# Two-layer transformer with gated attention and product-key expert feed-forward

A Trainium2 kernel in raw Bass, and a series of changes to it. Each change is traced through the code, then its result is given.

Two layers over 256 tokens run as four stages, one per layer and 128-token tile, and the scalar, tensor and vector engines walk the same `SCHEDULE`. A stage's front pieces do normalisation, projections, attention, output projection and the top-16 expert choice; its 16 units then each handle `RING` = 8 experts per token, interleaved with front pieces of the next stage. For a unit the gpsimd queue gathers rows of `down` and `up` by index, the vector engine forms dot products with `h_ffn`, and the scalar engine applies Gelu. The product with `gates` passes through `w_next` and `w_now` into scaled identities `diags`, which the tensor engine multiplies with `up_rows` into two PSUM accumulators. Counting semaphores such as `dots_done`, `gelu_done`, `w_ready`, `diag_ready` and `up_done` order the engines.

## The inputs

The reference program's inputs, by name, type and shape:

~~~text
x: float32 [1, 256, 1024]
attn_norm: float32 [2, 1024]
ffn_norm: float32 [2, 1024]
ev_w_in: float32 [1, 1024, 3592]
ev_forget_bias: float32 [1, 8]
ev_q_norm_a: float32 [1, 64]
ev_k_norm_a: float32 [1, 64]
ev_q_norm_b: float32 [1, 64]
ev_k_norm_b: float32 [1, 64]
ev_w_out: float32 [1, 1024, 1024]
od_w_in: float32 [1, 1024, 1280]
od_q_norm: float32 [1, 64]
od_k_norm: float32 [1, 64]
od_sinks: float32 [1, 16]
od_w_out: float32 [1, 1024, 1024]
peer_w_query: float32 [2, 1024, 1024]
peer_sub_keys: float32 [2, 8, 2, 128, 64]
peer_down: float32 [2, 16384, 1024]
peer_up: float32 [2, 16384, 1024]
~~~

## The kernel

This version passes the check below. Parts that the changes do not touch are left out, as marked.

~~~python
from contextlib import ExitStack
import concourse.bass as bass
from concourse import mybir
ALU = mybir.AluOpType
ACT = mybir.ActivationFunctionType
F32 = mybir.dt.float32
BF16 = mybir.dt.bfloat16
U32 = mybir.dt.uint32
AX_X = mybir.AxisListType.X
P = 128
D = 1024
KT = D // P
HD = 64
HEADS = 16
EPS = 1e-6
NEG_INF = -1e30
BIG = 3.0e38
SCALE = HD ** -0.5
ROT = 8
CW = 512
PH = 8
TK = 16
NK = 128
EXPERTS = NK * NK
STAGES = [(0, 0), (0, 1), (1, 0), (1, 1)]
RING = 8
DIAGS = RING
WSLOTS = 2
AUGW = HD + 2
C_ID, C_M0, C_TRI, C_ONES, C_M1, C_COS, C_SIN, C_IOTA, C_EPS, C_END = 0, 128, 384, 512, 640, 896, 912, 928, 944, 945
CHUNKS = [[(CW * c, CW) for c in range(7)] + [(7 * CW, 8)], [(0, CW), (CW, CW), (2 * CW, 256)]]
UNITS = PH * TK // RING
PIECE_CHUNKS = [{"proj0": (0, 1), "proj1": (2, 3, 4), "proj2": (5, 6, 7)},
                {"proj0": (0,), "proj1": (1,), "proj2": (2,)}]
FRONT = ["proj0", "proj1", "proj2", "heads", "attn0", "attn1", "attn2", "attn3", "out", "ffn",
         "topk0", "topk1", "topk2", "topk3"]
def schedule():
    steps = [("front", 0, p) for p in FRONT[:11]] + [("first dots",)]
    for s in range(4):
        steps.append(("open", s))
        if s == 0:
            pieces = [[(0, "topk1")], [(0, "topk2")], [(0, "topk3"), (1, "proj0")], [(1, "proj1")],
                      [(1, "proj2")], [(1, "heads")], [(1, "attn0")], [(1, "attn1")], [(1, "attn2")],
                      [(1, "attn3"), (1, "out")], [(1, "ffn"), (1, "topk0")], [(1, "topk1")],
                      [(1, "topk2"), (1, "topk3")]]
            ends = [0, 1, 2, 3, 4, 5, 6, 7, 8, 10, 12, 13, 14]
        elif s < 3:
            pieces = [[(s + 1, p) for p in FRONT[2 * i:2 * i + 2]] for i in range(7)]
            ends = [2, 4, 6, 8, 10, 12, 14]
        else:
            pieces, ends = [], []
        at = 0
        for end, ps in zip(ends, pieces):
            if end > at:
                steps.append(("units", s, at, end))
            steps += [("front", f, p) for f, p in ps]
            at = end
        steps += [("units", s, at, UNITS - 1), ("close", s)]
    return steps
SCHEDULE = schedule()
def q_head(layer, j):
    return j if layer == 1 or j < 8 else 16 + j - 8
def k_head(layer, j):
    return 16 + j // 8 if layer == 1 else 8 + j if j < 8 else 24 + j - 8
def k_rows(layer, j):
    return HD if layer == 1 or j < 8 else AUGW
class Banks:
    def __init__(self, full, free, tensors, uses):
        self.full, self.free, self.tensors = full, free, tensors
        self.number = {u: n for n, u in enumerate(uses)}
    def bank(self, use):
        return self.tensors[self.number[use] % 2]
    def freed(self, use):
        return self.free[self.number[use] % 2]
    def wait_room(self, eng, use):
        n = self.number[use]
        if n >= 2:
            eng.wait_ge(self.free[n % 2], n // 2)
    def wait_full(self, eng, use):
        eng.wait_ge(self.full, self.number[use] + 1)
    def wait_evacuated(self, eng, use):
        n = self.number[use]
        eng.wait_ge(self.free[n % 2], n // 2 + 1)
def build(nc, x_in, consts, attn_norm, ffn_norm, w_in0, fbias, head_gains0, w_out0, w_in1,
          head_gains1, sinks, w_out1, w_query, keys_t, down, up, out):
    ctx = ExitStack()
    with ctx:
        def sb(name, shape, dt=F32):
            return ctx.enter_context(nc.sbuf_tensor(name, shape, dt))
        def sem(name):
            return ctx.enter_context(nc.semaphore(name))
# ... lines 92 to 111 left out
        queries = raw[:, D:2 * D]
        aug = sb("aug", [P, 32, AUGW])
        onehot = aug[:, :, :].rearrange("p a b -> p (a b)")[:, 0:2 * TK * TK]
        q_t = sb("q_t", [AUGW, HEADS, P])
        k_t = sb("k_t", [AUGW, HEADS, 2 * P])
        v = sb("v", [P, 2, D])
        gate = sb("gate", [P, CW])
        probs = sb("probs", [P, 2, 2 * P])
        probs_t = sb("probs_t", [P, 2, 2 * P])
        ids = sb("ids", [P, 4 * PH * TK], U32)
        gates = sb("gates", [P, 4 * PH * TK])
        down_ids = sb("down_ids", [P, 2, RING], U32)
        up_ids = sb("up_ids", [P, 2, RING], U32)
        dots = sb("dots", [P, RING])
        gelus = sb("gelus", [P, RING])
        w_next = sb("w_next", [P, RING])
        w_now = sb("w_now", [P, RING])
        g_heads = [sb("g_heads0", [P, 4, HD]), sb("g_heads1", [P, 2, HD])]
        sink = sb("sink", [P, HEADS])
        f_bias = sb("f_bias", [P, 8])
        sumsq = sb("sumsq", [P, 1])
        rms = sb("rms", [P, 1])
        rstd = sb("rstd", [P, 1])
        head_ss = sb("head_ss", [P, 32])
        rope_tmp = raw[:, 0:4 * 18 * ROT].rearrange("p (a h r) -> p a h r", a=4, h=18)
        fz = sb("fz", [P, 4, 8])
        log_f = sb("log_f", [P, 2, 8])
        neg_max = sb("neg_max", [P, HEADS])
        row_sum = sb("row_sum", [P, HEADS])
        sink_e = sb("sink_e", [P, HEADS])
        neg_sink = sb("neg_sink", [P, HEADS])
# ... lines 143 to 154 left out
        def bank(name):
            return ctx.enter_context(nc.psum_tensor(name, [P, CW], F32))
# ... lines 157 to 201 left out
        def chunk_cols(use):
            kind, s, c = use
            return CHUNKS[STAGES[s][0]][c] if kind == "proj" else (CW * c, CW)
        def chunk_source(use):
            kind, s, c = use
            l = STAGES[s][0]
            a, w = chunk_cols(use)
            m = {"proj": (w_in0, w_in1), "out": (w_out0, w_out1), "wq": (w_query[0], w_query[1])}[kind][l]
            return m[:, a:a + w].rearrange("(kt p) n -> p kt n", p=P)
        def qk_group(s, g):
            l = STAGES[s][0]
            if g < 4:
                return [(q_head(l, j), j, k_rows(l, j)) for j in range(4 * g, 4 * g + 4)]
            if l == 0:
                return [(k_head(l, j), j, k_rows(l, j)) for j in range(4 * (g - 4), 4 * (g - 4) + 4)]
            return [(16 + i, i, HD) for i in range(2)]
        def v_cols(l, j):
            return slice(HD * j, HD * j + HD) if l == 0 else slice(HD * (j // 8), HD * (j // 8) + HD)
        def wait_residual(eng, s):
            for c in range(2):
                mm.wait_evacuated(eng, ("out", s, c))
        block = ctx.enter_context(nc.Block())
        @block.sync
        def _(sp):
            sp.dma_start(x[:, 0, :], x_in[0:P, :]).then_inc(x_in_sem[0], 16)
            sp.dma_start(cst[:, :], consts).then_inc(consts_in, 16)
            def layer_gains(l):
                sp.dma_start(gain_attn[:, :], attn_norm[l].partition_broadcast(P)).then_inc(norms_in, 16)
                sp.dma_start(gain_ffn[:, :], ffn_norm[l].partition_broadcast(P)).then_inc(norms_in, 16)
                sp.dma_start(keys[:, :, :], keys_t[:, l]).then_inc(keys_in, 16)
            layer_gains(0)
            sp.dma_start(g_heads[0][:, :, :], head_gains0.partition_broadcast(P)).then_inc(consts_in, 16)
            sp.dma_start(g_heads[1][:, :, :], head_gains1.partition_broadcast(P)).then_inc(consts_in, 16)
            sp.dma_start(sink[:, :], sinks.partition_broadcast(P)).then_inc(consts_in, 16)
            sp.dma_start(f_bias[:, :], fbias.partition_broadcast(P)).then_inc(consts_in, 16)
            for n, use in enumerate(chunk_list):
                if use == ("proj", 2, 0):
                    sp.wait_ge(h2_ready, 2)
                    mm.wait_full(sp, ("sc", 1, 3))
                    layer_gains(1)
                if n >= WSLOTS:
                    mm.wait_full(sp, chunk_list[n - WSLOTS])
                w = chunk_cols(use)[1]
                sp.dma_start(weights[:, n % WSLOTS, :, 0:w], chunk_source(use)).then_inc(weights_in[n % WSLOTS], 16)
                if n == 1:
                    sp.dma_start(x[:, 1, :], x_in[P:2 * P, :]).then_inc(x_in_sem[1], 16)
            for t in range(2):
                sp.wait_ge(x_out_ready, 2 * (2 + t) + 2)
                sp.dma_start(out[t * P:(t + 1) * P, :], x[:, t, :]).then_inc(out_written, 16)
            sp.wait_ge(out_written, 32)
        @block.gpsimd
        def _(pool):
            def gather(table, rows, id_column, k, landed):
                pool.indirect_dma_start(
                    out=rows[:, k, :], out_offset=None, in_=table,
                    in_offset=bass.IndirectOffsetOnAxis(ap=id_column, axis=0)).then_inc(landed[k], 16)
            def slot(n, k, parity, table, rows, ids_now, staged, used, landed):
                if not (isinstance(n, int) and n <= 0):
                    pool.wait_ge(used, RING * n + k + 1 - RING)
                    pool.sem_inc(slots_claimed, 1)
                if k == 0:
                    nc.gpsimd.tensor_copy(ids_now[:, parity, :], ids[:, bass.ds(RING * n, RING)]).then_inc(staged, 1)
                    pool.wait_ge(staged, n + 1)
                    pool.sem_inc(slots_claimed, 1)
                gather(table, rows, ids_now[:, parity, k:k + 1], k, landed)
            def down_slot(n, k, parity):
                slot(n, k, parity, down, down_rows, down_ids, down_staged, dots_done, down_in)
            def up_slot(n, k, parity):
                slot(n, k, parity, up, up_rows, up_ids, up_staged, up_done, up_in)
            def head(g, last=False):
                for half in range(2):
                    n = 2 * g + half
                    down_too = not (last and half == 1)
                    if half == 1 and down_too:
                        pool.wait_ge(ids_ready, g + 2)
                    for k in range(RING):
                        if down_too:
                            down_slot(n + 1, k, 1 - half)
                        up_slot(n, k, half)
            pool.wait_ge(ids_ready, 1)
            for k in range(RING):
                down_slot(0, k, 0)
            head(0)
            with pool.Fori(1, 4 * PH - 1) as g:
                head(g)
            head(4 * PH - 1, last=True)
        @block.scalar
        def _(act):
            def evacuate(banks, use, dst, src):
                banks.wait_full(act, use)
                nc.scalar.copy(dst, src).then_inc(banks.freed(use), 1)
            def transposed(kind, s):
                for i in range(2):
                    evacuate(tp, (kind, s, i), act_t[:, 4 * i:4 * i + 4, :],
                             tp.bank((kind, s, i))[:, :].rearrange("p (a b) -> p a b", a=4))
            def front(s, piece):
                l, t = STAGES[s]
                nkeys = (t + 1) * P
                if piece == "proj0":
                    if l == 0:
                        act.wait_ge(x_in_sem[t], 16)
                    else:
                        act.wait_ge(x_out_ready, 2 * (s - 2) + 2)
                    if s:
                        act.wait_ge(ids_ready, PH * s)
                    nc.scalar.activation(h_attn, x[:, t, :], ACT.Square, accum_out=sumsq[:, :]).then_inc(ss1_ready, 1)
                    act.wait_ge(ss1_ready, s + 1)
                    nc.scalar.activation(rms[:, :], sumsq[:, :], ACT.Sqrt, scale=1.0 / D, bias=eps).then_inc(rms1_ready, 1)
                    if s:
                        mm.wait_full(act, ("wq", s - 1, 1))
                    transposed("h1", s)
                if piece in PIECE_CHUNKS[l]:
                    for c in PIECE_CHUNKS[l][piece]:
                        use = ("proj", s, c)
                        b = mm.bank(use)
                        if l == 0:
# ... lines 318 to 323 left out
                            elif c == 6:
                                mm.wait_full(act, use)
                                nc.scalar.activation(gate[:, :], b[:, :], ACT.Exp, scale=-1.0).then_inc(mm.freed(use), 1)
                        elif c < 2:
                            evacuate(mm, use, raw[:, CW * c:CW * c + CW], b[:, :])
                        else:
                            mm.wait_full(act, use)
                            nc.scalar.copy(raw[:, 2 * CW:2 * CW + P], b[:, 0:P])
                            nc.scalar.copy(v[:, t, 0:P], b[:, P:2 * P]).then_inc(mm.freed(use), 1)
                elif piece == "heads":
                    nh = 32 if l == 0 else 18
                    for c in range(len(CHUNKS[l]) - (1 if l == 0 else 0)):
                        mm.wait_evacuated(act, ("proj", s, c))
                    nc.scalar.activation(aug[:, 0:nh, 0:HD], raw[:, 0:nh * HD].rearrange("p (h d) -> p h d", d=HD),
                                         ACT.Square).then_inc(squares_ready, 1)
                    act.wait_ge(head_ss_ready, s + 1)
                    nc.scalar.activation(head_ss[:, 0:nh], head_ss[:, 0:nh], ACT.Sqrt, scale=1.0 / HD,
                                         bias=eps).then_inc(head_rms_ready, 1)
                    if l == 0:
                        act.wait_ge(fz_ready, s + 1)
                        nc.scalar.activation(fz[:, 2, :], fz[:, 1, :], ACT.Exp).then_inc(fe_ready, 1)
                        act.wait_ge(fe_ready, s + 1)
                        nc.scalar.activation(fz[:, 3, :], fz[:, 2, :], ACT.Ln, bias=1.0).then_inc(fln_ready, 1)
                    for g in range(8 if l == 0 else 5):
# ... lines 348 to 354 left out
                elif piece.startswith("attn"):
                    first = 4 * int(piece[4])
                    def transposed_probs(j):
                        if j >= 2 or s:
                            act.wait_ge(pv_done, HEADS * s + j - 1)
                        evacuate(tp, ("PT", s, j), probs_t[:, j % 2, 0:nkeys], tp.bank(("PT", s, j))[:, 0:nkeys])
                    for j in range(first, first + 4):
                        mm.wait_evacuated(act, ("S", s, j))
                        nc.scalar.activation(probs[:, j % 2, 0:nkeys], probs[:, j % 2, 0:nkeys], ACT.Exp,
                                             scale=-1.0, bias=neg_max[:, j:j + 1],
# ... lines 365 to 367 left out
                        if l == 1 and j % 8 == 7:
                            i = j // 8
                            act.wait_ge(sink_in_ready, 2 * t + i + 1)
                            nc.scalar.activation(sink_e[:, 8 * i:8 * i + 8], sink_e[:, 8 * i:8 * i + 8],
                                                 ACT.Exp).then_inc(sink_e_ready, 1)
                    transposed_probs(first + 3)
                elif piece == "out":
                    mm.wait_full(act, ("proj", s, len(CHUNKS[l]) - 1))
                    transposed("att", s)
                elif piece == "ffn":
                    wait_residual(act, s)
                    nc.scalar.activation(queries, x[:, t, :], ACT.Square, accum_out=sumsq[:, :]).then_inc(ss2_ready, 1)
                    act.wait_ge(ss2_ready, s + 1)
                    nc.scalar.activation(rms[:, :], sumsq[:, :], ACT.Sqrt, scale=1.0 / D, bias=eps).then_inc(rms2_ready, 1)
                    mm.wait_full(act, ("out", s, 1))
                    transposed("h2", s)
                    for c in range(2):
                        evacuate(mm, ("wq", s, c), queries[:, CW * c:CW * c + CW], mm.bank(("wq", s, c))[:, :])
                    for g in range(4):
                        evacuate(tp, ("pq", s, g), q_t[0:HD, 4 * g:4 * g + 4, :],
                                 tp.bank(("pq", s, g))[0:HD, :].rearrange("p (a b) -> p a b", a=4))
                elif piece.startswith("topk"):
                    b = int(piece[4])
                    pair = best_v[:, 2 * b:2 * b + 2, :]
                    act.wait_ge(best_ready, 4 * s + b + 1)
                    nc.scalar.activation(pair, pair, ACT.Exp).then_inc(gexp_ready, 1)
            def gelu(u):
                act.wait_ge(dots_done, RING * (u + 1))
                nc.scalar.activation(gelus[:, :], dots[:, :], ACT.Gelu).then_inc(gelu_done, 1)
            def unit(u, with_down=True):
                act.wait_ge(w_ready, u + 1)
                nc.scalar.copy(w_now[:, :], w_next[:, :]).then_inc(w_taken, 1)
                act.wait_ge(w_taken, u + 1)
                for k in range(RING):
                    if not (isinstance(u, int) and RING * u + k + 1 - DIAGS <= 0):
                        act.wait_ge(up_done, RING * u + k + 1 - DIAGS)
                    nc.scalar.activation(diags[:, k, :], ident, ACT.Copy, scale=w_now[:, k:k + 1]).then_inc(diag_ready, 1)
                if with_down:
                    gelu(u + 1)
            act.wait_ge(consts_in, 5 * 16)
            for step in SCHEDULE:
                if step[0] == "front":
                    front(*step[1:])
                elif step[0] == "first dots":
                    gelu(0)
                elif step[0] == "units":
                    s, a, b = step[1:]
                    a, b = UNITS * s + a, UNITS * s + b
                    if a == 0:
                        unit(0)
                        a = 1
                    if b - a > 1:
                        with act.Fori(a, b) as u:
                            unit(u)
                    elif b > a:
                        unit(a)
                elif step[0] == "close":
                    s = step[1]
                    unit(UNITS * s + UNITS - 1, with_down=s < 3)
                    act.wait_ge(up_done, PH * TK * (s + 1))
                    for c in range(2):
                        nc.scalar.copy(x[:, STAGES[s][1], CW * c:CW * c + CW], acc[c][:, :]).then_inc(x_out_ready, 1)
        @block.tensor
        def _(pe):
            def transposes(kind, s, src):
                for i in range(2):
                    use = (kind, s, i)
                    tp.wait_room(pe, use)
                    for k in range(4):
                        last = nc.tensor.transpose(tp.bank(use)[:, k * P:(k + 1) * P],
                                                   src[:, (4 * i + k) * P:(4 * i + k + 1) * P], ident)
                    last.then_inc(tp_full, 1)
            def project(use):
                n = chunk_no[use]
                w = chunk_cols(use)[1]
                pe.wait_ge(weights_in[n % WSLOTS], 16 * (n // WSLOTS + 1))
                mm.wait_room(pe, use)
                for k in range(KT):
                    last = nc.tensor.matmul(mm.bank(use)[:, 0:w], act_t[:, k, :], weights[:, n % WSLOTS, k, 0:w],
                                            start=(k == 0), stop=(k == KT - 1))
                last.then_inc(mm_full, 1)
            def key_scores(s, g):
                use = ("sc", s, g)
                tp.wait_evacuated(pe, ("pq", s, g))
                mm.wait_room(pe, use)
                for i in range(4):
                    last = nc.tensor.matmul(mm.bank(use)[:, i * NK:(i + 1) * NK], q_t[0:HD, 4 * g + i, :],
                                            keys[:, 4 * g + i, :], start=True, stop=True)
                last.then_inc(mm_full, 1)
            def front(s, piece):
                l, t = STAGES[s]
# ... lines 459 to 467 left out
                elif piece == "heads":
                    if l == 0:
# ... lines 470 to 474 left out
                        nc.tensor.matmul(mm.bank(use)[:, 0:8], tri, log_f[:, t, :], start=(t == 0),
                                         stop=True).then_inc(mm_full, 1)
                    pe.wait_ge(aug_ready, s + 1)
                    for g in range(8 if l == 0 else 5):
                        use = ("qk", s, g)
                        tp.wait_room(pe, use)
                        for i, (place, _, rows) in enumerate(qk_group(s, g)):
                            last = nc.tensor.transpose(tp.bank(use)[0:rows, i * P:(i + 1) * P], aug[:, place, 0:rows], ident)
                        last.then_inc(tp_full, 1)
                elif piece.startswith("attn"):
                    first = 4 * int(piece[4])
                    for g in range(8 if l == 0 else 5):
                        tp.wait_evacuated(pe, ("qk", s, g))
                    def scores(j):
                        use = ("S", s, j)
                        rows = k_rows(l, j)
                        mm.wait_room(pe, use)
                        kj = j if l == 0 else j // 8
                        nc.tensor.matmul(mm.bank(use)[:, 0:nkeys], q_t[0:rows, j, :], k_t[0:rows, kj, 0:nkeys],
                                         start=True, stop=True).then_inc(mm_full, 1)
                    def values(j):
                        use = ("PT", s, j)
                        tp.wait_evacuated(pe, use)
                        if j % 8 == 0 and s:
                            pe.wait_ge(o_free, 2 * (s - 1) + j // 8 + 1)
                        o = o_banks[j // 8][:, (j % 8) * HD:(j % 8 + 1) * HD]
                        for i in range(t + 1):
                            last = nc.tensor.matmul(o, probs_t[:, j % 2, i * P:(i + 1) * P], v[:, i, v_cols(l, j)],
                                                    start=(i == 0), stop=(i == t))
                        last.then_inc(pv_done, 1)
                    scores(first)
                    scores(first + 1)
                    for j in range(first, first + 4):
# ... lines 508 to 510 left out
                        for i in range(t + 1):
                            last = nc.tensor.transpose(tp.bank(use)[:, i * P:(i + 1) * P],
                                                       probs[:, j % 2, i * P:(i + 1) * P], ident)
                        last.then_inc(tp_full, 1)
                        if j + 2 < first + 4:
                            scores(j + 2)
# ... lines 517 to 528 left out
                elif piece == "ffn":
# ... lines 530 to 537 left out
                    for g in range(4):
                        use = ("pq", s, g)
                        tp.wait_room(pe, use)
                        for i in range(4):
                            last = nc.tensor.transpose(tp.bank(use)[0:HD, i * P:(i + 1) * P],
                                                       queries[:, (4 * g + i) * HD:(4 * g + i + 1) * HD], ident)
                        last.then_inc(tp_full, 1)
                    pe.wait_ge(keys_in, 16 * (l + 1))
                    for g in range(2):
# ... lines 547 to 549 left out
            def residual(s):
                wait_residual(pe, s)
                if s:
                    pe.wait_ge(x_out_ready, 2 * s)
                for c in range(2):
                    nc.tensor.matmul(acc[c][:, :], ident, x[:, STAGES[s][1], CW * c:CW * c + CW], start=True, stop=False,
                                     skip_group_check=True)
            def unit(u, last=False):
                for k in range(RING):
                    pe.wait_ge(diag_ready, RING * u + k + 1)
                    pe.wait_ge(up_in[k], 16 * (u + 1))
                    for c in range(2):
                        ins = nc.tensor.matmul(acc[c][:, :], diags[:, k, :], up_rows[:, k, CW * c:CW * c + CW],
                                               start=False, stop=(last and k == RING - 1), skip_group_check=True)
                    ins.then_inc(up_done, 1)
            pe.wait_ge(consts_in, 5 * 16)
            for step in SCHEDULE:
                if step[0] == "front":
                    front(*step[1:])
                elif step[0] == "open":
                    residual(step[1])
                elif step[0] == "units":
                    s, a, b = step[1:]
                    a, b = UNITS * s + a, UNITS * s + b
                    if b - a > 1:
                        with pe.Fori(a, b) as u:
                            unit(u)
                    else:
                        unit(a)
                elif step[0] == "close":
                    unit(UNITS * step[1] + UNITS - 1, last=True)
        @block.vector
        def _(dve):
            steps = [0]
            def tick(ins):
                steps[0] += 1
                return ins.then_inc(dve_step, 1)
            def settle():
                dve.wait_ge(dve_step, steps[0])
            def link(ins):
                tick(ins)
                settle()
            def norm(x_t, gain, dst):
                link(nc.vector.reciprocal(rstd[:, :], rms[:, :]))
                return nc.vector.scalar_tensor_tensor(dst, x_t, rstd[:, 0:1], gain[:, :], ALU.mult, ALU.mult)
            def top16(values, place_v, place_i, scratch):
                link(nc.vector.max(place_v[:, 0:8], values))
                tick(nc.vector.max_index(place_i[:, 0:8], place_v[:, 0:8], values))
                link(nc.vector.match_replace(scratch, place_v[:, 0:8], values, -BIG))
                link(nc.vector.max(place_v[:, 8:16], scratch))
                return nc.vector.max_index(place_i[:, 8:16], place_v[:, 8:16], scratch)
            def front(s, piece):
                l, t = STAGES[s]
                nkeys = (t + 1) * P
                if piece == "proj0":
                    dve.wait_ge(rms1_ready, s + 1)
                    dve.wait_ge(norms_in, 32 * (l + 1))
                    norm(x[:, t, :], gain_attn, h_attn).then_inc(h1_ready, 1)
                elif piece == "heads":
                    if l == 0:
                        use = ("proj", s, 7)
                        mm.wait_full(dve, use)
                        ins = nc.vector.tensor_tensor(fz[:, 0, :], mm.bank(use)[:, 0:8], f_bias[:, :], ALU.add)
                        ins.then_inc(mm.freed(use), 1)
                        mm.wait_evacuated(dve, use)
                        link(nc.vector.tensor_scalar(fz[:, 1, :], fz[:, 0, :], -1.0, None, ALU.mult))
                        nc.vector.tensor_tensor(fz[:, 1, :], fz[:, 0, :], fz[:, 1, :], ALU.min).then_inc(fz_ready, 1)
                        link(nc.vector.tensor_scalar(fz[:, 0, :], fz[:, 0, :], 0.0, None, ALU.min))
                    nh = 32 if l == 0 else 18
                    dve.wait_ge(squares_ready, s + 1)
                    nc.vector.tensor_reduce(head_ss[:, 0:nh], aug[:, 0:nh, 0:HD], AX_X, ALU.add).then_inc(head_ss_ready, 1)
                    dve.wait_ge(head_rms_ready, s + 1)
                    link(nc.vector.reciprocal(head_ss[:, 0:nh], head_ss[:, 0:nh]))
                    link(nc.vector.tensor_tensor(
# ... lines 624 to 643 left out
                    if l == 0:
                        dve.wait_ge(fln_ready, s + 1)
                        nc.vector.tensor_tensor(log_f[:, t, :], fz[:, 0, :], fz[:, 3, :], ALU.subtract).then_inc(log_f_ready, 1)
                        use = ("F", s)
                        mm.wait_full(dve, use)
                        f = mm.bank(use)[:, 0:8].unsqueeze(2)
                        nc.vector.tensor_copy(aug[:, 16:24, HD:HD + 1], f)
# ... lines 651 to 680 left out
                elif piece == "out":
                    for i in range(2):
                        dve.wait_ge(pv_done, HEADS * s + 8 * (i + 1))
                        heads = slice(8 * i, 8 * i + 8)
                        o = attended[:, CW * i:CW * i + CW].rearrange("p (h d) -> p h d", d=HD)
# ... lines 686 to 689 left out
                    if l == 0:
                        dve.wait_ge(o_free, 2 * s + 2)
                        nc.vector.tensor_tensor(attended[:, CW:2 * CW], attended[:, CW:2 * CW], gate[:, :],
                                                ALU.mult).then_inc(gated, 1)
                    for c in range(2):
                        use = ("out", s, c)
                        mm.wait_full(dve, use)
                        xc = x[:, t, CW * c:CW * c + CW]
                        nc.vector.tensor_tensor(xc, xc, mm.bank(use)[:, :], ALU.add).then_inc(mm.freed(use), 1)
                elif piece == "ffn":
                    dve.wait_ge(rms2_ready, s + 1)
                    norm(x[:, t, :], gain_ffn, h_ffn[:, s % 2, :]).then_inc(h2_ready, 1)
                elif piece.startswith("topk"):
                    b = int(piece[4])
                    use = ("sc", s, b)
                    mm.wait_full(dve, use)
                    for i in range(4):
                        last = top16(mm.bank(use)[:, i * NK:(i + 1) * NK], top_v[:, i, :], top_i[:, i, :], rest[:, 0:NK])
                        if i < 3:
                            tick(last)
                    last.then_inc(mm.freed(use), 1)
                    mm.wait_evacuated(dve, use)
                    for h in range(2):
                        link(nc.vector.tensor_tensor(
# ... lines 714 to 736 left out
                    at = PH * TK * s + 2 * TK * b
                    nc.vector.tensor_copy(ids[:, at:at + 2 * TK], id_1[:, :]).then_inc(ids_ready, 2)
                    dve.wait_ge(gexp_ready, 4 * s + b + 1)
                    link(nc.vector.tensor_reduce(g_sum[:, :], pair, AX_X, ALU.add))
                    link(nc.vector.reciprocal(g_sum[:, :], g_sum[:, :]))
                    link(nc.vector.tensor_tensor(
                        gates[:, at:at + 2 * TK].rearrange("p (a b) -> p a b", a=2), pair,
                        g_sum[:, :].unsqueeze(2).to_broadcast([P, 2, TK]), ALU.mult))
            def unit(u, s):
                for k in range(RING):
                    dve.wait_ge(down_in[k], 16 * (u + 1))
                    nc.vector.scalar_tensor_tensor(
                        down_rows[:, k, :], down_rows[:, k, :], 1.0, h_ffn[:, s % 2, :], ALU.mult, ALU.mult,
                        accum_out=dots[:, k:k + 1]).then_inc(dots_done, 1)
                dve.wait_ge(gelu_done, u + 1)
                if not (isinstance(u, int) and u == 0):
                    dve.wait_ge(w_taken, u)
                nc.vector.tensor_tensor(w_next[:, :], gelus[:, :], gates[:, bass.ds(RING * u, RING)], ALU.mult).then_inc(w_ready, 1)
            dve.wait_ge(consts_in, 5 * 16)
            for g in (g_heads[0][:, 0, :], g_heads[0][:, 2, :], g_heads[1][:, 0, :]):
                link(nc.vector.tensor_scalar(g, g, SCALE, None, ALU.mult))
            link(nc.vector.tensor_scalar(neg_sink[:, :], sink[:, :], -1.0, None, ALU.mult))
            for step in SCHEDULE:
                if step[0] == "front":
                    front(*step[1:])
                elif step[0] == "first dots":
                    unit(0, 0)
                elif step[0] == "units":
                    s, a, b = step[1:]
                    a, b = UNITS * s + a + 1, UNITS * s + b + 1
                    if b - a > 1:
                        with dve.Fori(a, b) as u:
                            unit(u, s)
                    else:
                        unit(a, s)
                elif step[0] == "close" and step[1] < 3:
                    unit(UNITS * (step[1] + 1), step[1] + 1)
def kernel(x, attn_norm, ffn_norm, ev_w_in, ev_forget_bias, ev_q_norm_a, ev_k_norm_a,
           ev_q_norm_b, ev_k_norm_b, ev_w_out, od_w_in, od_q_norm, od_k_norm, od_sinks,
           od_w_out, peer_w_query, peer_sub_keys, peer_down, peer_up):
    import numpy as np
    import concourse.bacc as bacc
    from concourse.bass_utils import run_bass_kernel_spmd
    seq = np.arange(2 * P, dtype=np.float32)
    inv_freq = np.power(np.float32(500000.0), -np.arange(0, 2 * ROT, 2, dtype=np.float32) / np.float32(2 * ROT))
    ang = (seq[:, None] * inv_freq[None, :]).astype(np.float32)
    c = np.zeros((P, C_END), np.float32)
    i, j = np.arange(P)[:, None], np.arange(P)[None, :]
    c[:, C_ID:C_ID + P] = i == j
    c[:, C_M0 + P:C_M0 + 2 * P] = np.where(j <= i, 0.0, NEG_INF)
    c[:, C_M1 + P:C_M1 + 2 * P] = np.where(j <= i, 0.0, NEG_INF)
    c[:, C_M1:C_M1 + P] = np.where(j > i, 0.0, NEG_INF)
    c[:, C_TRI:C_TRI + P] = i <= j
    c[:, C_ONES:C_ONES + P] = 1.0
    for t in range(2):
        c[:, C_COS + ROT * t:C_COS + ROT * (t + 1)] = np.cos(ang[P * t:P * (t + 1)])
        c[:, C_SIN + ROT * t:C_SIN + ROT * (t + 1)] = np.sin(ang[P * t:P * (t + 1)])
    c[:, C_IOTA:C_IOTA + TK] = np.arange(TK)
    c[:, C_EPS] = EPS
    con = np.ascontiguousarray
    a = np.asarray
    arrays = {
        "x_in": con(a(x)[0]), "consts": c, "attn_norm": con(a(attn_norm)), "ffn_norm": con(a(ffn_norm)),
        "w_in0": con(a(ev_w_in)[0]), "fbias": con(a(ev_forget_bias)[0]),
        "head_gains0": np.stack([a(ev_q_norm_a)[0], a(ev_k_norm_a)[0], a(ev_q_norm_b)[0], a(ev_k_norm_b)[0]]),
        "w_out0": con(a(ev_w_out)[0]), "w_in1": con(a(od_w_in)[0]),
        "head_gains1": np.stack([a(od_q_norm)[0], a(od_k_norm)[0]]), "sinks": con(a(od_sinks)[0]),
        "w_out1": con(a(od_w_out)[0]), "w_query": con(a(peer_w_query)),
        "keys_t": con(a(peer_sub_keys).transpose(4, 0, 1, 2, 3).reshape(HD, 2, 2 * PH, NK)),
        "down": con(a(peer_down).reshape(2 * EXPERTS, D)), "up": con(a(peer_up).reshape(2 * EXPERTS, D)),
    }
    nc = bacc.Bacc("TRN2", target_bir_lowering=False, num_devices=1)
    args = [nc.dram_tensor(k, v.shape, mybir.dt.from_np(v.dtype), kind="ExternalInput").ap() for k, v in arrays.items()]
    args.append(nc.dram_tensor("out", (2 * P, D), F32, kind="ExternalOutput").ap())
    build(nc, *args)
    r = run_bass_kernel_spmd(nc, [arrays], core_ids=[0])
    return r.results[0]["out"].reshape(1, 2 * P, D)
~~~

## The check

Each version is built for the chip and then run in the instruction-level simulator with its race detector on. The run must end, and the outputs must be finite and agree with the reference within bounds. A version can fail by a data race (a PSUM bank conflict among them), a semaphore race, a deadlock, NaN or inf, wrong values, a read of memory that it has not written, or a refusal by the build. The simulator fills memory that was never written with NaN and refuses most reads of bytes that still belong to an earlier tile.

## Change 1, to the kernel above

~~~diff
--- before.py
+++ after.py
@@ -30,6 +30,7 @@
 C_ID, C_M0, C_TRI, C_ONES, C_M1, C_COS, C_SIN, C_IOTA, C_EPS, C_END = 0, 128, 384, 512, 640, 896, 912, 928, 944, 945
 CHUNKS = [[(CW * c, CW) for c in range(7)] + [(7 * CW, 8)], [(0, CW), (CW, CW), (2 * CW, 256)]]
 UNITS = PH * TK // RING
+AHEAD = 2
 PIECE_CHUNKS = [{"proj0": (0, 1), "proj1": (2, 3, 4), "proj2": (5, 6, 7)},
                 {"proj0": (0,), "proj1": (1,), "proj2": (2,)}]
 FRONT = ["proj0", "proj1", "proj2", "heads", "attn0", "attn1", "attn2", "attn3", "out", "ffn",
@@ -45,8 +46,8 @@
                       [(1, "topk2"), (1, "topk3")]]
             ends = [0, 1, 2, 3, 4, 5, 6, 7, 8, 10, 12, 13, 14]
         elif s < 3:
-            pieces = [[(s + 1, p) for p in FRONT[2 * i:2 * i + 2]] for i in range(7)]
-            ends = [2, 4, 6, 8, 10, 12, 14]
+            pieces = [[(s + 1, p)] for p in FRONT]
+            ends = list(range(1, 15))
         else:
             pieces, ends = [], []
         at = 0
@@ -55,7 +56,7 @@
                 steps.append(("units", s, at, end))
             steps += [("front", f, p) for f, p in ps]
             at = end
-        steps += [("units", s, at, UNITS - 1), ("close", s)]
+        steps += [("units", s, at, UNITS - AHEAD)] * (at < UNITS - AHEAD) + [("close", s)]
     return steps
 SCHEDULE = schedule()
 def q_head(layer, j):
@@ -124,7 +125,6 @@
         up_ids = sb("up_ids", [P, 2, RING], U32)
         dots = sb("dots", [P, RING])
         gelus = sb("gelus", [P, RING])
-        w_next = sb("w_next", [P, RING])
         w_now = sb("w_now", [P, RING])
         g_heads = [sb("g_heads0", [P, 4, HD]), sb("g_heads1", [P, 2, HD])]
         sink = sb("sink", [P, HEADS])
@@ -220,6 +220,7 @@
         def wait_residual(eng, s):
             for c in range(2):
                 mm.wait_evacuated(eng, ("out", s, c))
+        import os; print("SBUF left", nc.sbuf_bytes_remaining)
         block = ctx.enter_context(nc.Block())
         @block.sync
         def _(sp):
@@ -396,20 +397,23 @@
                 nc.scalar.activation(gelus[:, :], dots[:, :], ACT.Gelu).then_inc(gelu_done, 1)
             def unit(u, with_down=True):
                 act.wait_ge(w_ready, u + 1)
-                nc.scalar.copy(w_now[:, :], w_next[:, :]).then_inc(w_taken, 1)
+                if not (isinstance(u, int) and u == 0):
+                    act.wait_ge(diag_ready, RING * u)
+                nc.scalar.copy(w_now[:, :], gates[:, bass.ds(RING * u, RING)]).then_inc(w_taken, 1)
                 act.wait_ge(w_taken, u + 1)
                 for k in range(RING):
                     if not (isinstance(u, int) and RING * u + k + 1 - DIAGS <= 0):
                         act.wait_ge(up_done, RING * u + k + 1 - DIAGS)
                     nc.scalar.activation(diags[:, k, :], ident, ACT.Copy, scale=w_now[:, k:k + 1]).then_inc(diag_ready, 1)
                 if with_down:
-                    gelu(u + 1)
+                    gelu(u + AHEAD)
             act.wait_ge(consts_in, 5 * 16)
             for step in SCHEDULE:
                 if step[0] == "front":
                     front(*step[1:])
                 elif step[0] == "first dots":
-                    gelu(0)
+                    for u in range(AHEAD):
+                        gelu(u)
                 elif step[0] == "units":
                     s, a, b = step[1:]
                     a, b = UNITS * s + a, UNITS * s + b
@@ -423,7 +427,8 @@
                         unit(a)
                 elif step[0] == "close":
                     s = step[1]
-                    unit(UNITS * s + UNITS - 1, with_down=s < 3)
+                    for u in range(UNITS * (s + 1) - AHEAD, UNITS * (s + 1)):
+                        unit(u, with_down=s < 3)
                     act.wait_ge(up_done, PH * TK * (s + 1))
                     for c in range(2):
                         nc.scalar.copy(x[:, STAGES[s][1], CW * c:CW * c + CW], acc[c][:, :]).then_inc(x_out_ready, 1)
@@ -571,13 +576,15 @@
                 elif step[0] == "units":
                     s, a, b = step[1:]
                     a, b = UNITS * s + a, UNITS * s + b
-                    if b - a > 1:
+                    if b > a + 1:
                         with pe.Fori(a, b) as u:
                             unit(u)
                     else:
                         unit(a)
                 elif step[0] == "close":
-                    unit(UNITS * step[1] + UNITS - 1, last=True)
+                    s = step[1]
+                    for u in range(UNITS * (s + 1) - AHEAD, UNITS * (s + 1)):
+                        unit(u, last=u == UNITS * (s + 1) - 1)
         @block.vector
         def _(dve):
             steps = [0]
@@ -749,9 +756,8 @@
                         down_rows[:, k, :], down_rows[:, k, :], 1.0, h_ffn[:, s % 2, :], ALU.mult, ALU.mult,
                         accum_out=dots[:, k:k + 1]).then_inc(dots_done, 1)
                 dve.wait_ge(gelu_done, u + 1)
-                if not (isinstance(u, int) and u == 0):
-                    dve.wait_ge(w_taken, u)
-                nc.vector.tensor_tensor(w_next[:, :], gelus[:, :], gates[:, bass.ds(RING * u, RING)], ALU.mult).then_inc(w_ready, 1)
+                now = gates[:, bass.ds(RING * u, RING)]
+                nc.vector.tensor_tensor(now, gelus[:, :], now, ALU.mult).then_inc(w_ready, 1)
             dve.wait_ge(consts_in, 5 * 16)
             for g in (g_heads[0][:, 0, :], g_heads[0][:, 2, :], g_heads[1][:, 0, :]):
                 link(nc.vector.tensor_scalar(g, g, SCALE, None, ALU.mult))
@@ -760,17 +766,19 @@
                 if step[0] == "front":
                     front(*step[1:])
                 elif step[0] == "first dots":
-                    unit(0, 0)
+                    for u in range(AHEAD):
+                        unit(u, 0)
                 elif step[0] == "units":
                     s, a, b = step[1:]
-                    a, b = UNITS * s + a + 1, UNITS * s + b + 1
+                    a, b = UNITS * s + a + AHEAD, UNITS * s + b + AHEAD
                     if b - a > 1:
                         with dve.Fori(a, b) as u:
                             unit(u, s)
                     else:
                         unit(a, s)
                 elif step[0] == "close" and step[1] < 3:
-                    unit(UNITS * (step[1] + 1), step[1] + 1)
+                    for u in range(AHEAD):
+                        unit(UNITS * (step[1] + 1) + u, step[1] + 1)
 def kernel(x, attn_norm, ffn_norm, ev_w_in, ev_forget_bias, ev_q_norm_a, ev_k_norm_a,
            ev_q_norm_b, ev_k_norm_b, ev_w_out, od_w_in, od_q_norm, od_k_norm, od_sinks,
            od_w_out, peer_w_query, peer_sub_keys, peer_down, peer_up):
~~~

The change runs dots and GELU two units ahead through `AHEAD`, multiplies into `gates` in place of `w_next`, adds a `diag_ready` wait, and interleaves stages 1 and 2 one front piece per unit. Two things are to be checked: whether `gelu(u + AHEAD)` overwrites `gelus` only after the multiply of unit u + 1 has read it, and whether the unchanged one-ahead `down_slot` gathers let every engine progress.

`gelu(u + AHEAD)` writes `gelus` after waiting for `dots_done` 8u + 24, all eight dots of unit u + 2. On the vector engine the multiply of unit u + 1 stands before those eight dots, and the Trainium skill's page "PSUM — Partial Sum Buffer" calls that queue strict FIFO. Its read of `gelus` is therefore past. The product stays in the unit's own columns of `gates`, and `act.wait_ge(diag_ready, RING * u)` holds `w_now` until the earlier diagonals have completed.

The gpsimd queue issues unit u + 2's down rows beside unit u + 1's up rows. The eighth down gather follows up waits of at most `up_done` 8u + 7, which tensor `unit(u)` supplies. The scalar engine issues that unit's diagonals before `gelu(u + 2)`, and its up rows were issued one half earlier. The three engines share each step, with the vector engine on unit u + 2, so no wait points to a later step. `(at < UNITS - AHEAD)` drops an empty step, and "close" runs the last two units. Head 7 needs `ids_ready` 9 before unit 16's down rows and unit 15's up rows, and `topk0` of stage 1 follows unit 11; in stages 1 and 2 the next `topk0` follows the eleventh unit.

Verdict: it passes the check.

Result: the version passed the check.

## Change 2, on top of change 1

~~~diff
--- before.py
+++ after.py
@@ -46,8 +46,8 @@
                       [(1, "topk2"), (1, "topk3")]]
             ends = [0, 1, 2, 3, 4, 5, 6, 7, 8, 10, 12, 13, 14]
         elif s < 3:
-            pieces = [[(s + 1, p)] for p in FRONT]
-            ends = list(range(1, 15))
+            pieces = [[(s + 1, p) for p in FRONT[2 * i:2 * i + 2]] for i in range(7)]
+            ends = [2, 4, 6, 8, 10, 12, 14]
         else:
             pieces, ends = [], []
         at = 0
@@ -270,18 +270,18 @@
             def up_slot(n, k, parity):
                 slot(n, k, parity, up, up_rows, up_ids, up_staged, up_done, up_in)
             def head(g, last=False):
+                if not last:
+                    pool.wait_ge(ids_ready, g + 2)
                 for half in range(2):
                     n = 2 * g + half
-                    down_too = not (last and half == 1)
-                    if half == 1 and down_too:
-                        pool.wait_ge(ids_ready, g + 2)
                     for k in range(RING):
-                        if down_too:
-                            down_slot(n + 1, k, 1 - half)
+                        if not last:
+                            down_slot(n + AHEAD, k, half)
                         up_slot(n, k, half)
             pool.wait_ge(ids_ready, 1)
-            for k in range(RING):
-                down_slot(0, k, 0)
+            for n in range(AHEAD):
+                for k in range(RING):
+                    down_slot(n, k, n)
             head(0)
             with pool.Fori(1, 4 * PH - 1) as g:
                 head(g)
@@ -397,8 +397,6 @@
                 nc.scalar.activation(gelus[:, :], dots[:, :], ACT.Gelu).then_inc(gelu_done, 1)
             def unit(u, with_down=True):
                 act.wait_ge(w_ready, u + 1)
-                if not (isinstance(u, int) and u == 0):
-                    act.wait_ge(diag_ready, RING * u)
                 nc.scalar.copy(w_now[:, :], gates[:, bass.ds(RING * u, RING)]).then_inc(w_taken, 1)
                 act.wait_ge(w_taken, u + 1)
                 for k in range(RING):
@@ -576,7 +574,7 @@
                 elif step[0] == "units":
                     s, a, b = step[1:]
                     a, b = UNITS * s + a, UNITS * s + b
-                    if b > a + 1:
+                    if b - a > 1:
                         with pe.Fori(a, b) as u:
                             unit(u)
                     else:
~~~

The change gathers down rows `AHEAD` units early, restores paired front pieces for stages 1 and 2, and drops the `diag_ready` wait before the copy into `w_now`. Two things are to be checked: whether the copy into `w_now` is ordered after the previous unit's `diags` activations that read it, and whether `down_slot(n + AHEAD, k, half)` overwrites `down_ids` and `down_rows` only after their last use.

`unit(u)` copies into `w_now` after `act.wait_ge(w_ready, u + 1)`, and the eight `diags` activations of unit u - 1 read `w_now[:, k:k + 1]`. In stage 0, `Fori(8, 10)` runs two units with no front piece between. For u = 9, `w_ready` 10 comes from the vector multiply of unit 9, which waited for `gelu(9)`, issued at the end of scalar `unit(7)`. Unit 8's own waits add `w_taken` 9, its copy, and `up_done` 64, all of unit 7. `gelu(10)` adds `dots_done` 88, and the last of those gathers follows an up gather that waited for `up_done` 63.

The newest scalar instruction covered is thus unit 8's copy. Its first `diags` activation is not, yet unit 9's copy overwrites `w_now`. The Trainium skill's page "PSUM — Partial Sum Buffer" calls the Scalar queue strict FIFO, which orders starts and gives no completion.

The other place holds. `down_slot(n + AHEAD, k, half)` waits for `dots_done` 8(n + 1) + k + 1, slot k's last reader. At k = 0 that covers all dots of unit n, so its gathers have finished with `down_ids`.

Verdict: it fails with a data race.

Result: the version failed with a data race.

~~~text
RaceCondition: Single-core race (core 0)
WRITE(w_now) without proper synchronization with prior op READ(w_now) which is Activation instruction #202, but this WRITE is only synchronized with Activation instructions through #201.
Prior Instruction I-1199 : ACT Activation wait:S[up_done]>=R[Activation_tmp_1196] out=[dt.float32@diags_set:[[1024, 128], [1, 128]]] in=[dt.float32@cst_set:[[945, 128], [1, 128]], 0, dt.float32@w_now_set:[[8, 128], [1, 1]], 0] func=ActivationFunctionType.Copy  update:S[diag_ready]++1
Current Instruction I-1188 : ACT TensorCopy out=[dt.float32@w_now_set:[[8, 128], [1, 8]]] in=[dt.float32@gates_set:R[Activation_tmp_1193][[512, 128], [1, 8]]]  update:S[w_taken]++1
~~~

## Change 3, on top of change 1

~~~diff
--- before.py
+++ after.py
@@ -270,18 +270,18 @@
             def up_slot(n, k, parity):
                 slot(n, k, parity, up, up_rows, up_ids, up_staged, up_done, up_in)
             def head(g, last=False):
+                if not last:
+                    pool.wait_ge(ids_ready, g + 2)
                 for half in range(2):
                     n = 2 * g + half
-                    down_too = not (last and half == 1)
-                    if half == 1 and down_too:
-                        pool.wait_ge(ids_ready, g + 2)
                     for k in range(RING):
-                        if down_too:
-                            down_slot(n + 1, k, 1 - half)
+                        if not last:
+                            down_slot(n + AHEAD, k, half)
                         up_slot(n, k, half)
             pool.wait_ge(ids_ready, 1)
-            for k in range(RING):
-                down_slot(0, k, 0)
+            for n in range(AHEAD):
+                for k in range(RING):
+                    down_slot(n, k, n)
             head(0)
             with pool.Fori(1, 4 * PH - 1) as g:
                 head(g)
~~~

The change makes the gather queue fetch two units of down rows first, then stay `AHEAD` units ahead, with the `ids_ready` wait at the start of `head`. Two things are to be checked: whether waiting for `ids_ready` before both halves never blocks up gathers needed to produce those ids, and whether `down_ids` parity `half` and the `dots_done` waits protect every slot until its reader finishes.

`head(g)` serves units 2g and 2g + 1 and, except for the last head, first waits for `ids_ready` g + 2. Each `topk` piece adds 2, so a stage adds 8. Heads 0 to 6 of stage 0 need 2 to 8, which its own `topk0` to `topk3` supply, all placed before unit 2, with `topk1` before unit 0. Head 7 needs 9, from `topk0` of stage 1. That piece follows unit 11, whose up rows belong to head 5, while head 7 holds back the up rows of units 14 and 15 and the down rows of units 16 and 17. In stages 1 and 2 `topk0` follows the eleventh unit, so the blocked gathers are again not needed to reach it. Within a head, up slot k of unit u stands behind a down slot needing dots of unit u + 1, which the vector engine runs one unit-step earlier.

The gather of unit n + 2 into `down_rows[:, k, :]` waits for `dots_done` 8(n + 1) + k + 1, the dot that last read that slot. At k = 0 the count 8(n + 1) + 1 includes all eight dots of unit n. Each followed its `down_in` wait, so unit n's gathers have landed and `down_ids` of parity `half` is free.

Verdict: it passes the check.

Result: the version passed the check.

## Change 4, on top of change 3

~~~diff
--- before.py
+++ after.py
@@ -766,19 +766,17 @@
                 if step[0] == "front":
                     front(*step[1:])
                 elif step[0] == "first dots":
-                    for u in range(AHEAD):
-                        unit(u, 0)
+                    unit(0, 0)
                 elif step[0] == "units":
                     s, a, b = step[1:]
-                    a, b = UNITS * s + a + AHEAD, UNITS * s + b + AHEAD
+                    a, b = UNITS * s + a + 1, UNITS * s + b + 1
                     if b - a > 1:
                         with dve.Fori(a, b) as u:
                             unit(u, s)
                     else:
                         unit(a, s)
                 elif step[0] == "close" and step[1] < 3:
-                    for u in range(AHEAD):
-                        unit(UNITS * (step[1] + 1) + u, step[1] + 1)
+                    unit(UNITS * (step[1] + 1), step[1] + 1)
 def kernel(x, attn_norm, ffn_norm, ev_w_in, ev_forget_bias, ev_q_norm_a, ev_k_norm_a,
            ev_q_norm_b, ev_k_norm_b, ev_w_out, od_w_in, od_q_norm, od_k_norm, od_sinks,
            od_w_out, peer_w_query, peer_sub_keys, peer_down, peer_up):
~~~

The change returns the vector engine to one unit of lookahead, while the scalar engine, tensor engine, gathers and schedule keep `AHEAD`. Two things are to be checked: whether the vector engine's `unit` calls cover every unit index once and in order, and whether `gelu(1)` at "first dots" can receive its `dots_done` count before the vector engine needs `gexp_ready` from `topk1`.

At "first dots" the vector engine runs `unit(0, 0)` alone, a "units" step runs 16s + a + 1 to 16s + b, and "close" runs 16(s + 1). `schedule` stops its steps at `UNITS - AHEAD` = 14, so stage 0 yields 0, then 1 to 14, then 16. Unit 15 is never run, nor are 31, 47 and 63. That fault lies fifteen units in, and another is met first.

After `gelu(0)` the scalar engine calls `gelu(1)`, which waits for `dots_done` 16. `unit(0, 0)` has left the count at 8. The vector engine's next work is `topk1`, which waits for `gexp_ready` 4 * 0 + 1 + 1 = 2. `topk0` supplied 1, and the second increment belongs to the scalar engine's `topk1`, behind `gelu(1)`. The dots of unit 1 stand behind `topk1` on the vector queue, although their rows are already gathered.

So the scalar engine waits for the vector engine and the vector engine for the scalar engine. The gpsimd queue stops in `down_slot` of unit 2 at `dots_done` 9, and the tensor engine at `diag_ready` 1.

Verdict: it deadlocks.

Result: the version deadlocked.

~~~text
DeadlockException: Deadlock detected!
simulate(): machine quiescent with 20 timeline(s) still parked — deadlock:
  core 0 I-221: parked on SemWait { wait: SyncWait { sync_type: semaphore, id: 157, ant_name: Some("dots_done"), wait_mode: sem_ge_imm, wait_value: Some(9), wait_reg: None }, receive_overhead_ns: 8 }
  core 0 I-2954: parked on SemWait { wait: SyncWait { sync_type: semaphore, id: 161, ant_name: Some("diag_ready"), wait_mode: sem_ge_imm, wait_value: Some(1), wait_reg: None }, receive_overhead_ns: 12 }
  core 0 I-6025: parked on SemWait { wait: SyncWait { sync_type: semaphore, id: 136, ant_name: Some("gexp_ready"), wait_mode: sem_ge_imm, wait_value: Some(2), wait_reg: None }, receive_overhead_ns: 7 }
[cut]
~~~

## Change 5, on top of change 1

~~~diff
--- before.py
+++ after.py
@@ -46,8 +46,8 @@
                       [(1, "topk2"), (1, "topk3")]]
             ends = [0, 1, 2, 3, 4, 5, 6, 7, 8, 10, 12, 13, 14]
         elif s < 3:
-            pieces = [[(s + 1, p)] for p in FRONT]
-            ends = list(range(1, 15))
+            pieces = [[(s + 1, p) for p in FRONT[2 * i:2 * i + 2]] for i in range(7)]
+            ends = [2, 4, 6, 8, 10, 12, 14]
         else:
             pieces, ends = [], []
         at = 0
@@ -576,7 +576,7 @@
                 elif step[0] == "units":
                     s, a, b = step[1:]
                     a, b = UNITS * s + a, UNITS * s + b
-                    if b > a + 1:
+                    if b - a > 1:
                         with pe.Fori(a, b) as u:
                             unit(u)
                     else:
~~~

The change returns stages 1 and 2 to two front pieces after every two units, and respells the tensor engine's loop test, leaving the gathers one unit ahead. Two things are to be checked: whether down gathers, interleaved with up gathers waiting on `up_done`, can feed both units of a step, and whether `Fori` bounds offset by `AHEAD` keep the vector engine within its stage's `h_ffn` half.

The gpsimd queue issues unit u + 2's down rows beside unit u + 1's up rows. In a step of units u and u + 1, the eighth down gather of u + 2 follows an up wait of `up_done` 8u + 7, supplied by tensor `unit(u)`. The scalar engine issues those diagonals before `gelu(u + 2)`, and the up rows of u came a half earlier. The eighth gather of u + 3 needs `up_done` 8u + 15, from tensor `unit(u + 1)`. Its diagonals come between `gelu(u + 2)` and `gelu(u + 3)`, on `w_ready` u + 2 from the step before. Both units are fed. Head 8s + 7 needs `ids_ready` 8s + 9 in its second half, and `topk0` of stage s + 1 follows unit 16s + 11.

Steps run from 0 to 14, so `UNITS * s + a + AHEAD` and its partner give vector units 16s + 2 to 16s + 15, all reading `h_ffn[:, s % 2, :]`. The next stage's first two run in "close" with `step[1] + 1`, after its `ffn` piece, at end 10 (end 12 in stage 0), wrote the other half. That half's last dots were unit 16s - 1, in the preceding stage's last "units" step. On integers the respelt test is the same.

Verdict: it passes the check.

Result: the version passed the check.
